# A change to a kernel

A Trainium2 kernel in raw Bass. Each change is traced through the code before it is run; then its result is given, and at the end why.

## The inputs

From the reference program:

~~~python
D_MODEL = 1024
BATCH = 1
SEQ = 1024
DEPTH = 1
PLE_DIM = 256
GRID_W = 64
H_DIFF = 4
DH_DIFF = 64
DV_DIFF = 2 * DH_DIFF
H_NA = 8
DH_NA = 64
WIN_R = 8
WIN_C = 16
N_BUCKETS = 32
MAX_DIST = 128
Q_BLOCK = 128
W_A = H_DIFF * DV_DIFF
W_B = H_NA * DH_NA
D_MIX = W_A + W_B
SPLITS = (
    2 * H_DIFF * DH_DIFF,
    2 * H_DIFF * DH_DIFF,
    W_A,
    W_A,
    W_B,
    W_B,
    W_B,
    W_B,
)
D_IN = sum(SPLITS)
EPS = 1e-6
NEG = -1e30
_first_inputs = first_inputs
_narrow_inputs = first_inputs
DEPTH_2 = 2
SSM_GROUP = 16
N_GROUPS = D_MODEL // SSM_GROUP
SSM_STATE = 64
DT_MIN = 1e-3
DT_MAX = 1e-1
N_HEADS = 8
QK_NOPE = 128
QK_ROPE = 64
V_HEAD = 128
Q_LORA = 384
KV_LORA = 256
ROPE_THETA = 10000.0
SM_SCALE = (QK_NOPE + QK_ROPE) ** -0.5
NEG_INF = -1e30
D_FF = 4 * D_MODEL
N_A_LAYERS = DEPTH_2 // 2
N_B_LAYERS = DEPTH_2 - N_A_LAYERS
DN_ALPHA = (2 * DEPTH_2) ** 0.25
DN_BETA = (8 * DEPTH_2) ** -0.25
LN_EPS = 1e-5
RMS_EPS = 1e-6
_drawn_inputs = setup_inputs
def setup_inputs(seed=0):
    out = dict(first_inputs(seed))
    for name, value in second_inputs(seed + 1).items():
        if name != "x":
            out[name + "_2"] = value
    return out
def setup_inputs(seed=0):
    import zlib
    import numpy as np
    out = dict(_drawn_inputs(seed))
    spreads = {}
    factors = {'ssm_lam_re_2': 8.0,
     'ssm_lam_im_2': 2.829,
     'ssm_log_dt_2': 2.872,
     'ssm_b_re_2': 3.937,
     'ssm_b_im_2': 3.941,
     'ssm_c_re_2': 4.003,
     'ssm_c_im_2': 3.935,
     'kv_norm_g_2': 8.0,
     'q_norm_g_2': 8.0}
    for name, (base, spread) in spreads.items():
        noise = np.random.default_rng([zlib.crc32(name.encode()), seed]).standard_normal(out[name].shape)
        drawn = base * np.exp(spread * noise) if base else spread * noise
        out[name] = __import__('jax').numpy.asarray(drawn.astype(out[name].dtype))
    for name, factor in factors.items():
        out[name] = (out[name] * factor).astype(out[name].dtype)
    return out
~~~

## The kernel

This version passes the check below. Parts that the changes do not touch are left out, as marked.

~~~python
from contextlib import ExitStack
import numpy as np
import concourse.bass as bass
from concourse import mybir
F32 = mybir.dt.float32
F32R = mybir.dt.float32r
I32 = mybir.dt.int32
ALU = mybir.AluOpType
ACT = mybir.ActivationFunctionType
AX_X = mybir.AxisListType.X
P = 128
SEQ = 1024
D = 1024
NT = SEQ // P
KT = D // P
HALF = 512
CH = 256
# ... lines 18 to 20 left out
NEG = -1e30
H_DIFF, DH = 4, 64
H_NA = 8
GRID_W, WIN_R, WIN_C = 64, 8, 16
LAM_INIT = 0.8 - 0.6
PLE = 256
N_GROUPS, GCH, NST = 64, 16, 64
# ... lines 28 to 30 left out
N_HEADS, NOPE, ROPE, VH = 8, 128, 64, 128
Q_LORA, KV_LORA = 384, 256
SM_SCALE = float((NOPE + ROPE) ** -0.5)
# ... lines 34 to 46 left out
        self.hi, self.lo = hi, lo
    def at(self, *idx):
        return Pair(self.hi[idx], self.lo[idx])
def f32(ap):
    return ap.bitcast(F32)
def mm3(nc, out, a, b, start, stop):
    nc.tensor.matmul(out, a.hi, b.hi, start=start, stop=False)
    nc.tensor.matmul(out, a.hi, b.lo, start=False, stop=False)
    return nc.tensor.matmul(out, a.lo, b.hi, start=False, stop=stop)
class Chip:
    def __init__(self, nc, ctx):
        self.nc, self.ctx, self.count = nc, ctx, 0
        self.ps = ctx.enter_context(nc.psum_tensor("banks", [P, 8, HALF], F32))
        self.strips = ctx.enter_context(nc.semaphore("bias_strips_written"))
        self.edges = ctx.enter_context(nc.semaphore("grid_strips_written"))
        self.ident = self.at("ident", 206, [P, P])
# ... lines 63 to 66 left out
    def at(self, name, kb, shape, dt=F32):
        self.count += 1
        return self.nc.alloc_sbuf_tensor_at(f"{name}_{self.count}", shape, dt, offset=int(BASE + kb * KB))
    def pair(self, name, kb, shape):
        size = 4 * int(np.prod(shape[1:])) / KB
        return Pair(self.at(name + "_hi", kb, shape, F32R), self.at(name + "_lo", kb + size, shape, F32R))
USED = []
def sems(nc, ctx, prefix, names):
    made = [nc.alloc_semaphore(name=f"{prefix}_{n}") for n in names.split()]
    USED.extend(made)
    return made
# ... lines 78 to 84 left out
def stage_constants(nc, chip, io, x, x_rows, x_tiles):
    with ExitStack() as ctx:
        s_load, s_set, s_sel, s_mm, s_v, s_e, s_st, s_pad, s_rpb = sems(nc, ctx, "c", "load set sel mm v e st pad rpb")
        lamv = chip.at("lamv", 10, [1, 4, DH])
        prod = chip.at("lamprod", 11, [1, 2, DH])
# ... lines 90 to 161 left out
def stage_norm_transpose(nc, chip, tag, x, dst, token_order, kind, gain=None, shift=None, source=None, tiles=None,
# ... lines 163 to 165 left out
    with ExitStack() as ctx:
        s_g, s_stat, s_rstd, s_half, s_norm, s_t, s_hi, s_lo, s_ch, s_out = sems(
# ... lines 168 to 201 left out
        def _(dve):
            ticks = [0]
            def link(ins):
                ticks[0] += 1
                ins.then_inc(s_ch, 1)
                dve.wait_ge(s_ch, ticks[0])
# ... lines 208 to 230 left out
            def low_parts(j):
                for u, (jj, q) in enumerate(quads):
# ... lines 233 to 236 left out
                    src = chip.ps[0:cw, u % 8, 0:w * P].rearrange("p (k c) -> p k c", k=w)
                    hi, lo = (view(t, j, q, w) for t in (dst.hi, dst.lo))
# ... lines 239 to 278 left out
        def _(act):
            if dst is None:
                return
            for u, (j, q) in enumerate(quads):
                w = min(4, nk - q)
                act.wait_ge(s_t, u + 1)
                src = chip.ps[0:cw, u % 8, 0:w * P].rearrange("p (k c) -> p k c", k=w)
# ... lines 286 to 295 left out
    def __init__(self, nc, chip, ctx, tag, kb, kt, cols, sources, per=1):
        self.nc, self.kt, self.cols, self.sources, self.per = nc, kt, cols, sources, per
# ... lines 298 to 300 left out
        self.landed, self.hi, self.split, self.held = sems(nc, ctx, tag, "landed hi split held")
        self.begun = False
    def load(self, eng, n, first=False):
        if not first:
            eng.wait_ge(self.split, n)
        for dst, src in self.sources(self.raw, n):
# ... lines 307 to 339 left out
def stage_project(nc, chip, io, tag, ws, xt, gq, gk, qk, v, y, ycol):
    with ExitStack() as ctx:
# ... lines 342 to 395 left out
        def _(act):
# ... lines 397 to 399 left out
            with act.Fori(0, 2) as i:
                def root(u):
                    act.wait_ge(s_ms, i * 8 + (u + 3))
                    act.wait_ge(s_qk, i * 8 + (u + 3))
                    nc.scalar.activation(rinv[:, u % 2, :], chip.ps[:, 4 + u % 4, :], ACT.Sqrt,
                                         bias=chip.eps[:, :]).then_inc(s_rms, 1)
# ... lines 406 to 412 left out
            for u in range(4 * NT):
                act.wait_ge(s_mm, 16 + u + 1)
                c, t = (u // NT) % 2, u % NT
                src = chip.ps[:, u % 8, 0:CH]
# ... lines 417 to 445 left out
def stage_diff_attention(nc, chip, io, qk, v, y):
    SW = STRIP_W
    with ExitStack() as ctx:
# ... lines 449 to 454 left out
        at = chip.at("probsT", 191, [P, 2, SEQ])
        gain = chip.at("subgain", 199, [P, HALF])
        junk = chip.at("junk", 201, [P, P])
        mx = chip.at("mx", 201.5, [P, 2, 2])
# ... lines 459 to 492 left out
        def _(pe):
# ... lines 494 to 497 left out
            with pe.Fori(0, 2) as i:
                def scores(u):
                    e, t = u // NT, u % NT
                    pe.wait_ge(s_qz, i * 4 + 2 * e + 2)
                    for c in range(2):
                        pe.wait_ge(s_add, i * (2 * U) + (2 * u + c + 1))
                        for h in range(2):
                            last = nc.tensor.matmul(
                                chip.ps[:, 2 * c + h, :], qz[:, e, c, t * P:(t + 1) * P],
                                qk[:, 1, bass.ds(i * 2 + e, 1), h * HALF:(h + 1) * HALF].rearrange("p a n -> p (a n)"),
                                start=True, stop=True)
                        last.then_inc(s_sc, 1)
# ... lines 510 to 534 left out
        def _(act):
            act.wait_ge(s_z0, 1)
            with act.Fori(0, 2) as i:
# ... lines 538 to 545 left out
                def expo(u):
                    act.wait_ge(s_nm, i * U + (u + 1))
                    for c in range(2):
                        nc.scalar.activation(s[:, u % 2, c, :], s[:, u % 2, c, :], ACT.Exp, bias=mx[:, u % 2, c:c + 1],
                                             accum_out=z[:, u % 2, c:c + 1]).then_inc(s_exp, 1)
# ... lines 551 to 620 left out
def stage_neighbourhood(nc, chip, io, qk, v, y):
    ROWS0 = 6
    SW, IW = 14 * GRID_W, 10 * GRID_W
    reach = {0: (0, 4, 6), 1: (0, 4, 4), 6: (4, 4, 2), 7: (4, 4, 0)}
    with ExitStack() as ctx:
        s_str = sems(nc, ctx, "nastrip", "0 1")
        (s_mask, s_z0, s_qz, s_bias, s_sc, s_add, s_nm, s_exp, s_r, s_t, s_ta, s_td, s_o, s_out, s_m2, s_held) = sems(
            nc, ctx, "na", "mask z0 qz bias sc add nm exp r t ta td o out m2 held")
        edge = chip.at("edge", 144, [P, 2, SW])
        inner = chip.at("inner", 151, [P, 2, IW])
        mask = chip.at("mask", 156, [P, GRID_W + IW])
        qz = chip.at("qz", 159, [P, 2, SEQ])
        s = chip.at("scores", 167, [P, 2, IW])
        at = chip.at("probsT", 172, [P, 2, IW])
        mx = chip.at("mx", 177, [P, 2, 1])
# ... lines 636 to 639 left out
        def keys(t):
            first, n, col = reach.get(t, (t - 2, 5, None))
# ... lines 642 to 668 left out
        def _(pe):
# ... lines 670 to 673 left out
            with pe.Fori(0, H_NA // 2) as i:
                def scores(u):
                    e, t = u // NT, u % NT
                    first, n, _ = keys(t)
                    pe.wait_ge(s_qz, i * 2 + e + 1)
                    pe.wait_ge(s_add, i * U + (u + 1))
                    for c0, w in ((0, HALF), (HALF, P))[:1 + (n == 5)]:
                        last = nc.tensor.matmul(
                            chip.ps[:, 2 * (u % 2) + c0 // HALF, 0:w], qz[:, e, t * P:(t + 1) * P],
                            qk[:, 1, bass.ds(i, 1), first * P + c0:first * P + c0 + w].rearrange("p a n -> p (a n)"),
                            start=True, stop=True)
                    last.then_inc(s_sc, 1)
# ... lines 686 to 694 left out
                def values(u):
                    e = u // NT
                    first, n, _ = keys(u % NT)
# ... lines 698 to 713 left out
        def _(act):
            act.wait_ge(s_z0, 1)
            with act.Fori(0, H_NA // 2) as i:
# ... lines 717 to 722 left out
                def expo(u):
                    w = keys(u % NT)[1] * P
                    act.wait_ge(s_nm, i * U + (u + 1))
                    nc.scalar.activation(s[:, u % 2, 0:w], s[:, u % 2, 0:w], ACT.Exp, bias=mx[:, u % 2, :],
                                         accum_out=z[:, u % 2, :]).then_inc(s_exp, 1)
# ... lines 728 to 735 left out
        def _(dve):
            with dve.Fori(0, H_NA // 2) as i:
                def biased(u):
                    e, t = u // NT, u % NT
                    first, n, row = keys(t)
# ... lines 741 to 743 left out
                    bias = inner[:, e, :] if row is None else edge[:, e, row * GRID_W:row * GRID_W + w]
                    src = chip.ps[:, 2 * (u % 2):2 * (u % 2) + 2, :].rearrange("p a n -> p (a n)")[:, 0:w]
# ... lines 746 to 772 left out
def stage_product(nc, chip, io, tag, ws, act_pair, stride, x, x_scale, load_x=None):
    chunks = D // CH
    with ExitStack() as ctx:
# ... lines 776 to 784 left out
        def _(pe):
            pe.sem_inc(s_ev, 8)
            with pe.Fori(0, chunks // 2) as i:
                for b in range(2):
                    pe.wait_ge(ws.split, i * 2 + (b + 1))
                    for t in range(NT):
                        pe.wait_ge(s_ev, i * (2 * NT) + (b * NT + t + 1))
                        for k in range(KT):
                            cols = [strided_columns(a, k, t) if stride else a[:, k, t * P:(t + 1) * P]
# ... lines 794 to 815 left out
def embedding_stream(nc, chip, io):
    KP = PLE // P
    wg = io["w_ple_gate"].rearrange("(k p) n -> p k n", p=P)
    wp = io["w_ple_proj"].rearrange("(k p) n -> p k n", p=P)
# ... lines 820 to 822 left out
def stage_gated_embedding(nc, chip, io, ws, xt, pt, x):
    KP = PLE // P
    chunks = D // CH
    with ExitStack() as ctx:
        s_mm, s_sig, s_pr, s_ev = sems(nc, ctx, "ge", "mm sig pr ev")
# ... lines 828 to 868 left out
        at = chip.at
# ... lines 870 to 877 left out
def stage_s5_tables(nc, chip, io, t):
    with ExitStack() as ctx:
        s_ld, s_tr, s_v, s_e = sems(nc, ctx, "t5", "ld tr v e")
# ... lines 881 to 922 left out
        def _(dve):
            ticks = [0]
            def link(ins):
                ticks[0] += 1
                ins.then_inc(s_v, 1)
                dve.wait_ge(s_v, ticks[0])
# ... lines 929 to 1005 left out
            for c in range(2):
                for n in range(2):
                    for h in range(2):
                        src = chip.ps[NST * h:NST * h + NST, 4 + 2 * c + n, :].rearrange("p (a q c) -> p a q c", q=2, c=GCH)
                        link(nc.vector.tensor_copy(t.c[c][NST * h:NST * h + NST, n * 16:(n + 1) * 16, :], src[:, :, h, :]))
def stage_s5(nc, chip, io, t, x, y):
    NB, PB, GB = 8, 4, 8
    with ExitStack() as ctx:
        (s_z, s_q, s_p, s_pt, s_ptc, s_kt, s_ktc, s_tm, s_xb, s_ut, s_uc, s_s, s_h, s_y, s_g, s_k, s_kp, s_bb, s_hz,
         s_dk, s_held, s_sr) = sems(
# ... lines 1016 to 1019 left out
        kt = chip.at("kt", 143, [GCH, GB, P])
# ... lines 1021 to 1027 left out
        diag = chip.at("diag", 179, [GCH, GB, GCH])
# ... lines 1029 to 1046 left out
        def _(sp):
            def body(b, e):
                sp.wait_ge(s_ktc, b + 2)
                sp.sem_inc(s_held, 1)
                sp.wait_ge(s_y, b + 1)
                sp.sem_inc(s_held, 1)
                for j in range(CL):
                    sp.dma_start(tm[e][GCH * j:GCH * j + GCH, :, GCH * j:P], kt[:, :, 0:P - GCH * j]).then_inc(s_tm, 16)
# ... lines 1055 to 1058 left out
        def _(pool):
# ... lines 1060 to 1064 left out
            def body(b, e):
                ops = [0]
                def tt(out, a, bb, op):
# ... lines 1068 to 1070 left out
                    pool.sem_inc(s_held, 1)
# ... lines 1072 to 1076 left out
                pool.sem_inc(s_held, 1)
# ... lines 1078 to 1084 left out
                pool.sem_inc(s_held, 1)
# ... lines 1086 to 1091 left out
                pool.sem_inc(s_held, 1)
# ... lines 1093 to 1095 left out
                nc.gpsimd.tensor_tensor(p[0][:, :, :, :], w[0], w[1], ALU.subtract).then_inc(s_p, 1)
                pool.wait_ge(s_p, b * 2 + 1)
                pool.sem_inc(s_held, 1)
                tt(w[0], bs[0], ar[1], ALU.mult)
                tt(w[1], bs[1], ar[0], ALU.mult)
                nc.gpsimd.tensor_tensor(p[1][:, :, :, :], w[0], w[1], ALU.add).then_inc(s_p, 1)
                pool.wait_ge(s_p, b * 2 + 2)
            turns(pool, body)
        @block.tensor
        def _(pe):
# ... lines 1106 to 1108 left out
            def front(b, e):
# ... lines 1110 to 1112 left out
                pe.sem_inc(s_held, 1)
# ... lines 1114 to 1127 left out
                pe.wait_ge(s_p, b * 2 + 2)
# ... lines 1129 to 1142 left out
            def back(b, e):
# ... lines 1144 to 1146 left out
                pe.sem_inc(s_held, 1)
# ... lines 1148 to 1158 left out
        def _(act):
            act.sem_inc(s_g, 2)
            act.sem_inc(s_uc, 2)
            def front(b, e):
                act.wait_ge(s_kt, b + 1)
                for c in range(2):
                    nc.scalar.activation(bbs[c][:, :, :], t.bb[c][:, bass.ds(b * PB, PB), :], ACT.Copy).then_inc(s_bb, 1)
                act.wait_ge(s_ut, b + 1)
                nc.scalar.activation(xb[:, :, :, :].rearrange("p g j c -> p j g c"),
                                     x[:, :, bass.ds(b * P, P)].rearrange("p j (g c) -> p j g c", c=GCH),
                                     ACT.Copy).then_inc(s_xb, 1)
                act.wait_ge(s_ut, b + 2)
                act.wait_ge(s_y, b + 1)
                for n in range(2):
                    nc.scalar.activation(u[e][:, 4 * n:4 * n + 4, :].rearrange("p g n -> p (g n)"), chip.ps[:, 4 + n, :],
                                         ACT.Copy).then_inc(s_uc, 1)
                act.wait_ge(s_pt, b + 2)
                act.wait_ge(s_s, b + 1)
                for c in range(2):
                    nc.scalar.activation(pt[c][:, :, :].rearrange("p a n -> p (a n)"), chip.ps[:, 6 + c, :],
                                         ACT.Copy).then_inc(s_ptc, 1)
# ... lines 1180 to 1187 left out
        def _(dve):
# ... lines 1189 to 1194 left out
            def body(b, e):
# ... lines 1196 to 1209 left out
                nc.vector.tensor_tensor(kt[:, :, 0:GCH], kt[:, :, 0:GCH], diag[:, :, :], ALU.add).then_inc(s_ktc, 1)
# ... lines 1211 to 1246 left out
def stage_glu(nc, chip, io, ws, yt, gt):
    with ExitStack() as ctx:
        s_mm, s_sig, s_pr, s_hi, s_lo = sems(nc, ctx, "glu", "mm sig pr hi lo")
        sig = chip.at("glusig", 200, [P, HALF])
        pr = chip.at("gluprod", 202, [P, 2, HALF])
# ... lines 1252 to 1259 left out
        def _(pe):
            pe.sem_inc(s_pr, 4)
            with pe.Fori(0, KT // 2) as i:
                for b in range(2):
                    pe.wait_ge(ws.split, i * 2 + (b + 1))
                    for h in range(2):
                        u = 2 * b + h
                        pe.wait_ge(s_pr, i * 4 + (u + 1))
# ... lines 1268 to 1274 left out
        def _(act):
            act.sem_inc(s_lo, 2)
            with act.Fori(0, KT // 2) as i:
                for u in range(4):
                    act.wait_ge(s_mm, i * 4 + (u + 1))
                    act.wait_ge(s_pr, i * 4 + (u + 4))
                    nc.scalar.activation(sig[:, :], chip.ps[:, 2 * u + 1, :], ACT.Sigmoid).then_inc(s_sig, 1)
                    act.wait_ge(s_pr, i * 4 + (u + 5))
                    hi = gt.hi[:, bass.ds(i * 2 + u // 2, 1), (u % 2) * HALF:(u % 2 + 1) * HALF]
                    nc.scalar.activation(hi.rearrange("p a n -> p (a n)"), pr[:, u % 2, :], ACT.Copy).then_inc(s_hi, 1)
        @block.vector
        def _(dve):
            with dve.Fori(0, KT // 2) as i:
                for u in range(4):
                    dve.wait_ge(s_sig, i * 4 + (u + 1))
                    dve.wait_ge(s_lo, i * 4 + (u + 1))
                    nc.vector.tensor_tensor(pr[:, u % 2, :], chip.ps[:, 2 * u, :], sig[:, :], ALU.mult).then_inc(s_pr, 1)
                    dve.wait_ge(s_hi, i * 4 + (u + 1))
                    hi, lo = (t[:, bass.ds(i * 2 + u // 2, 1), (u % 2) * HALF:(u % 2 + 1) * HALF].rearrange(
                        "p a n -> p (a n)") for t in (gt.hi, gt.lo))
                    nc.vector.tensor_tensor(lo, pr[:, u % 2, :], f32(hi), ALU.subtract).then_inc(s_lo, 1)
# ... lines 1296 to 1299 left out
def stage_mlp(nc, chip, tag, ws1, w2, xt, x):
# ... lines 1301 to 1303 left out
    with ExitStack() as ctx:
        ws2 = Stream(nc, chip, ctx, tag + "w2", 136, M, D, lambda raw, n: [
            (raw[:, :, :], w2_v[bass.ds(n, 1), :, :, :].rearrange("a p m n -> p (a m) n"))])
        s_m1, s_relu, s_sq, s_ahi, s_alo, s_m2, s_acc, s_fr = sems(nc, ctx, tag, "m1 relu sq ahi alo m2 acc fr")
# ... lines 1308 to 1355 left out
        def _(act):
            act.sem_inc(s_alo, 2)
            with act.Fori(0, NB // 2) as i:
                for b in range(2):
                    for u in range(U1):
# ... lines 1361 to 1365 left out
                        nc.scalar.activation(hidden(a.hi, u), r[:, u % 2, :], ACT.Copy).then_inc(s_ahi, 1)
        @block.vector
        def _(dve):
            with dve.Fori(0, NB // 2) as i:
                for b in range(2):
                    for u in range(U1):
# ... lines 1372 to 1374 left out
                        nc.vector.tensor_tensor(hidden(a.lo, u), r[:, u % 2, :], f32(hidden(a.hi, u)),
                                                ALU.subtract).then_inc(s_alo, 1)
# ... lines 1377 to 1381 left out
class LatentWeights:
    def __init__(self, nc, chip, io):
        self.nc, self.io = nc, io
        self.landed = sems(nc, None, "latld", "kv q")
        self.hi, self.split = sems(nc, None, "latw", "hi split")
        self.raw = [chip.at("kvraw", 96, [P, KT, KV_LORA + ROPE]), chip.at("qraw", 106, [P, KT, Q_LORA])]
        self.bufs = [chip.pair("kvp", 118, [P, KT, KV_LORA + ROPE]), chip.pair("qp", 138, [P, KT, Q_LORA])]
    def load(self, sp, n, first=True):
        for m, name in enumerate(("kv_w_a_2", "q_w_a_2")):
            sp.dma_start(self.raw[m][:, :, :], self.io[name].rearrange("(k p) n -> p k n", p=P)).then_inc(self.landed[m], 16)
    def do_split(self, pool, n, b):
        for m in range(2):
            pool.wait_ge(self.landed[m], 16)
            self.nc.gpsimd.tensor_copy(self.bufs[m].hi[:, :, :], self.raw[m][:, :, :]).then_inc(self.hi, 1)
            pool.wait_ge(self.hi, m + 1)
            self.nc.gpsimd.tensor_tensor(self.bufs[m].lo[:, :, :], self.raw[m][:, :, :], f32(self.bufs[m].hi[:, :, :]),
                                         ALU.subtract).then_inc(self.split, 1)
def stage_latents(nc, chip, io, weights, xt, ckv, krope, cq, cos, sin):
    with ExitStack() as ctx:
        wp = weights.bufs
        s_mm, s_ev, s_v, s_e, s_rt, s_sqd = sems(nc, ctx, "lat", "mm ev v e rt sqd")
# ... lines 1403 to 1410 left out
        rt = [chip.at(f"krt{n}", 170.25 + n / 8, [P, ROPE // 2]) for n in range(4)]
# ... lines 1412 to 1432 left out
        def _(act):
# ... lines 1434 to 1438 left out
            for n, (dst, width) in enumerate(((ckv, KV_LORA + ROPE), (cq, Q_LORA))):
                for t in range(NT):
                    act.wait_ge(s_mm, n * NT + t + 1)
                    nc.scalar.activation(dst[:, t, 0:width], chip.ps[:, t, 0:width], ACT.Copy).then_inc(s_ev, 1)
            act.wait_ge(s_v, LAT_ANG)
            nc.scalar.activation(sin[:, :, :], red[:, :, :], ACT.Sin).then_inc(s_e, 1)
            nc.scalar.activation(cos[:, :, :], red[:, :, :], ACT.Sin, scale=0.5).then_inc(s_e, 1)
        @block.vector
        def _(dve):
            ticks = [0]
            def link(ins):
                ticks[0] += 1
                ins.then_inc(s_v, 1)
                dve.wait_ge(s_v, ticks[0])
            dve.wait_ge(s_e, 64)
            link(nc.vector.tensor_copy(posf[:, :], post[:, :]))
            link(nc.vector.tensor_tensor(ang[:, :, :], posf[:, :].unsqueeze(2).to_broadcast([P, NT, ROPE // 2]),
                                         freq[:, :].unsqueeze(1).to_broadcast([P, NT, ROPE // 2]), ALU.mult))
            link(nc.vector.tensor_scalar(rq[:, :, :], ang[:, :, :], INV_2PI, ROUND_MAGIC, ALU.mult, ALU.add))
            link(nc.vector.tensor_scalar(rq[:, :, :], rq[:, :, :], -ROUND_MAGIC, None, ALU.add))
            src = ang
            for part in (PI_A, PI_B, PI_C):
                link(nc.vector.scalar_tensor_tensor(red[:, :, :], rq[:, :, :], -part, src[:, :, :], ALU.mult, ALU.add))
                src = red
# ... lines 1463 to 1465 left out
            link(nc.vector.tensor_tensor(cos[:, :, :], cos[:, :, :], cos[:, :, :], ALU.mult))
            link(nc.vector.tensor_scalar(cos[:, :, :], cos[:, :, :], -2.0, 1.0, ALU.mult, ALU.add))
# ... lines 1468 to 1471 left out
                                                   ALU.mult, ALU.add, var[:, n, t:t + 1]).then_inc(s_sqd, 1)
                    dve.wait_ge(s_sqd, n * NT + t + 1)
                link(nc.vector.tensor_scalar(var[:, n, :], var[:, n, :], 1.0 / width, EPS, ALU.mult, ALU.add))
                assert ticks[0] == LAT_VAR + n, ticks
            for t in range(NT):
                x1, x2 = (ckv[:, t, KV_LORA + 32 * h:KV_LORA + 32 * h + 32] for h in range(2))
                c, s_ = cos[:, t, :], sin[:, t, :]
                link(nc.vector.tensor_tensor(rt[0][:, :], x1, c, ALU.mult))
                link(nc.vector.tensor_tensor(rt[1][:, :], x2, s_, ALU.mult))
                link(nc.vector.tensor_tensor(rt[2][:, :], x1, s_, ALU.mult))
# ... lines 1482 to 1487 stand in the diff
                    link(nc.vector.scalar_tensor_tensor(dst[:, t, 0:width], dst[:, t, 0:width], var[:, n, t:t + 1],
                                                        gains[n][:, :], ALU.mult, ALU.mult))
def stage_attention(nc, chip, io, ckvt, cqt, kropet, cos, sin, ot):
    KQ, KV = Q_LORA // P, KV_LORA // P
    wkv_v = io["kv_w_b_2"].rearrange("(k p) n -> p k n", p=P)
# ... lines 1493 to 1514 stand in the diff
            def load(h):
                sp.dma_start(raw[0][:, :, :], wkv_v[:, :, bass.ds(h * KW, KW)]).then_inc(s_ld, 16)
                sp.dma_start(raw[1][:, :, :], wq_v[:, :, bass.ds(h * QW, QW)]).then_inc(s_ld, 16)
            load(0)
            with sp.Fori(1, N_HEADS) as h:
                sp.wait_ge(s_wsp, h * 2)
# ... lines 1521 to 1529 stand in the diff
                pool.wait_ge(s_pj, h * 4 + 4)
                pool.sem_inc(s_held, 1)
                for n in range(2):
                    nc.gpsimd.tensor_copy(wp[n].hi[:, :, :], raw[n][:, :, :]).then_inc(s_hi, 1)
                    pool.wait_ge(s_hi, h * 2 + n + 1)
                    nc.gpsimd.tensor_tensor(wp[n].lo[:, :, :], raw[n][:, :, :], f32(wp[n].hi[:, :, :]),
                                            ALU.subtract).then_inc(s_wsp, 1)
# ... lines 1537 to 1559 stand in the diff
                                   ckvt.at(slice(None), k, slice(half * HALF, half * HALF + HALF)), k == 0, k == KV - 1)
                last.then_inc(s_pj, 1)
                for half in range(2):
                    for k in range(KQ):
                        last = mm3(nc, chip.ps[:, 2 + half, :], wp[1].at(slice(None), k, slice(0, NOPE)),
# ... lines 1565 to 1604 stand in the diff
                    last.then_inc(s_o, 1)
# ... lines 1606 to 1683 stand in the diff
        chip = Chip(nc, ctx)
        x_rows = io["x"].rearrange("(p j) d -> p j d", j=NT)
        x_first = chip.at("x", 64, [P, NT, D])
        x_tiles = sems(nc, None, "x", " ".join(str(j) for j in range(NT)))
        stage_constants(nc, chip, io, x_first, x_rows, x_tiles)
        xt = chip.pair("xt", 0, [P, KT, SEQ])
        ws = project_stream(nc, chip, io, "pa", 0)
        stage_norm_transpose(nc, chip, "n1", x_first, xt, True, "rms", gain=io["norm_g"], tiles=x_tiles,
                             junk_kb=100, eps=EPS, ahead=ws)
        qk = chip.at("qk", 64, [P, 2, 4, SEQ])
        v = chip.at("v", 96, [P, NT, HALF])
        y = chip.at("y", 112, [P, NT, D])
        stage_project(nc, chip, io, "pa", ws, xt, io["q_norm_a"], io["k_norm_a"], qk, v, y, 0)
        stage_diff_attention(nc, chip, io, qk, v, y)
        ws = project_stream(nc, chip, io, "pb", 4 * HALF)
        stage_project(nc, chip, io, "pb", ws, xt, io["q_norm_b"], io["k_norm_b"], qk, v, y, HALF)
        stage_neighbourhood(nc, chip, io, qk, v, y)
        yt = chip.pair("yt", 0, [P, KT, SEQ])
        ws = product_stream(nc, chip, "wo", io["w_out"], 144)
        stage_norm_transpose(nc, chip, "n2", y, yt, False, None, ahead=ws)
        x = chip.at("x1", 64, [P, NT, D])
        stage_product(nc, chip, io, "wo", ws, yt, True, x, 1.0, load_x=x_rows)
        xt = chip.pair("x1t", 0, [P, KT, SEQ])
        ws = embedding_stream(nc, chip, io)
        stage_norm_transpose(nc, chip, "n3", x, xt, False, None, ahead=ws, parts="load")
        p_nat = chip.at("p", 96, [P, NT, PLE])
        pt = chip.pair("pt", 104, [P, PLE // P, SEQ])
        stage_norm_transpose(nc, chip, "n4", p_nat, pt, False, None, cols=PLE,
# ... lines 1712 to 1718 left out
        y5t = chip.pair("y5t", 96, [P, KT, SEQ])
        ws = glu_stream(nc, chip, io)
        stage_norm_transpose(nc, chip, "n5", y5, y5t, False, None, ahead=ws)
        gt = chip.pair("gt", 0, [P, KT, SEQ])
        stage_glu(nc, chip, io, ws, y5t, gt)
        stage_product(nc, chip, io, "so", product_stream(nc, chip, "so", io["ssm_w_out_2"], 96), gt, False, x, ALPHA)
        def norm(tag, name, layer, dst, order, rescale, **more):
            stage_norm_transpose(nc, chip, tag, x, dst, order, "ln", gain=io[f"{name}_g_2"][layer],
                                 shift=io[f"{name}_b_2"][layer], junk_kb=180, rescale=rescale, **more)
        ht = chip.pair("h1t", 0, [P, KT, SEQ])
        ws = mlp_stream(nc, chip, "f1", io["w_ff1_2"][0])
        norm("n6", "ln_mix", 0, ht, False, ALPHA, ahead=ws)
        stage_mlp(nc, chip, "f1", ws, io["w_ff2_2"][0], ht, x)
        ht = chip.pair("h2t", 0, [P, KT, SEQ])
        weights = LatentWeights(nc, chip, io)
# ... lines 1734 to 1749 stand in the diff
        stage_product(nc, chip, io, "ao", product_stream(nc, chip, "ao", io["attn_w_o_2"], 160), ot, True, x, 1.0)
        ht = chip.pair("h3t", 0, [P, KT, SEQ])
        ws = mlp_stream(nc, chip, "f2", io["w_ff1_2"][1])
        norm("n11", "ln_mix", 1, ht, False, ALPHA, ahead=ws)
        stage_mlp(nc, chip, "f2", ws, io["w_ff2_2"][1], ht, x)
        norm("n12", "ln_ffn", 1, None, False, None, store=io["out"].rearrange("(p j) d -> p j d", j=NT))
def t5_bucket(rel):
    n = abs(rel)
    edges = (8, 12, 16, 23, 32, 46, 64, 91)
    b = n if n < 8 else 7 + sum(n >= e for e in edges)
    return (16 if rel > 0 else 0) + b
def shape_constants():
    onehot = np.zeros((32, 2048), np.float32)
    for m in range(2 * SEQ - 1):
        onehot[t5_bucket(m - (SEQ - 1)), m] = 1.0
    c = np.arange(GRID_W)
    start = np.clip(c - WIN_C // 2, 0, GRID_W - WIN_C)
    col = np.where((c[None, :] >= start[:, None]) & (c[None, :] < start[:, None] + WIN_C), 0.0, NEG)
    inner = np.tile(col[None, :, None, :], (2, 1, 10, 1))
    inner[0, :, 8:] = NEG
    inner[1, :, 0] = NEG
    inner[1, :, 9] = NEG
    mask = np.concatenate([np.tile(col, (2, 1)), inner.reshape(P, -1)], axis=1).astype(np.float32)
    freq = (10000.0 ** (-np.arange(ROPE // 2, dtype=np.float32) / np.float32(ROPE // 2))).astype(np.float32)
    return {"c_onehot": onehot, "c_namask": mask, "c_freq": freq}
# ... lines 1775 to 1808 left out
~~~

## The check

Each version is built for the chip and then run in the instruction-level simulator with its race detector on. The run must end, and the outputs must be finite and agree with the reference within bounds. A version can fail by a data race, a semaphore race, a deadlock, NaN or inf, wrong values, a read of memory that it has not written, or a refusal by the build. The simulator fills memory that was never written with NaN and refuses most reads of bytes that still belong to an earlier tile.

## Change 1, to the kernel above

~~~diff
--- before.py
+++ after.py
@@ -1482,6 +1482,7 @@
                 link(nc.vector.tensor_tensor(rt[3][:, :], x2, c, ALU.mult))
                 link(nc.vector.tensor_tensor(krope[:, t, 0:32], rt[0][:, :], rt[1][:, :], ALU.subtract))
                 link(nc.vector.tensor_tensor(krope[:, t, 32:64], rt[2][:, :], rt[3][:, :], ALU.add))
+            link(nc.vector.tensor_copy(krope[:, :, ROPE:2 * ROPE], krope[:, :, 0:ROPE]))
             for n, (dst, width) in enumerate(((ckv, KV_LORA), (cq, Q_LORA))):
                 dve.wait_ge(s_rt, NT * (n + 1))
                 for t in range(NT):
@@ -1493,22 +1494,25 @@
     wq_v = io["q_w_b_2"].rearrange("(k p) n -> p k n", p=P)
     QW, KW = NOPE + ROPE, NOPE + VH
     with ExitStack() as ctx:
-        (s_ld, s_hi, s_wsp, s_pj, s_pa, s_pd, s_rk, s_qr, s_qrt, s_qrc, s_sc, s_mx, s_nm, s_ex, s_r, s_p, s_t, s_ta,
-         s_td, s_o, s_oh, s_ol, s_mask, s_held, s_d) = sems(
-            nc, ctx, "at", "ld hi wsp pj pa pd rk qr qrt qrc sc mx nm ex r p t ta td o oh ol mask held d")
+        (s_ld, s_hi, s_wsp, s_pj, s_ph, s_pl, s_pd, s_rk, s_qrt, s_qrh, s_qrl, s_sc, s_mx, s_nm, s_ex, s_r, s_dg,
+         s_t, s_ta, s_td, s_o, s_pr, s_oh, s_ol, s_mask, s_held, s_rz, s_rc) = sems(
+            nc, ctx, "at", "ld hi wsp pj ph pl pd rk qrt qrh qrl sc mx nm ex r dg t ta td o pr oh ol mask held rz rc")
         raw = [chip.at("kvw", 160, [P, KV, KW]), chip.at("qw", 162, [P, KQ, QW])]
-        wp = [chip.pair("kvwp", 164.5, [P, KV, KW]), chip.pair("qwp", 168.5, [P, KQ, QW])]
-        kt = chip.at("kt", 173, [P, SEQ])
-        qt = chip.at("qt", 177, [P, SEQ])
-        qrt = chip.at("qrt", 181, [ROPE, SEQ])
-        v = chip.at("v", 185, [P, NT, VH])
-        qr = chip.at("qr", 189, [P, NT, ROPE])
-        rt = [chip.at(f"rt{n}", 191 + n, [P, NT, ROPE // 2]) for n in range(4)]
-        mask = chip.at("causal", 195, [P, SEQ])
+        wp = [chip.pair("kvwp", 164.25, [P, KV, KW]), chip.pair("qwp", 168.25, [P, KQ, QW])]
+        kt = chip.pair("kt", 172.75, [P, SEQ])
+        qt = chip.pair("qt", 180.75, [P, SEQ])
+        qrt = chip.at("qrt", 188.75, [P, SEQ], F32R)
+        v = chip.at("v", 192.75, [P, NT, VH])
+        qr = chip.at("qr", 196.75, [P, NT, 2, ROPE])
+        mx = chip.at("mx", 200.75, [P, 2])
+        z = chip.at("z", 200.8125, [P, 2])
+        ones = chip.at("ones", 201, [P, P])
+        mask = chip.at("causal", 201.5, [P, P])
+        diag = chip.at("diag", 202, [P, 2, P])
+        prod = chip.at("prod", 203, [P, 2, VH])
+        rt = [chip.at(f"rt{n}", 48 + n, [P, NT, ROPE // 2]) for n in range(4)]
         s = chip.at("s", 48, [P, 2, SEQ])
         pt = chip.at("pt", 56, [P, 2, SEQ])
-        mx = chip.at("mx", 199, [P, 2])
-        z = chip.at("z", 199.25, [P, 2])
         block = ctx.enter_context(nc.Block())
         @block.sync
         def _(sp):
@@ -1521,9 +1525,10 @@
                 load(h)
         @block.gpsimd
         def _(pool):
+            nc.gpsimd.memset(ones[:, :], 1.0).then_inc(s_mask, 1)
             nc.gpsimd.memset(mask[:, :], 0.0).then_inc(s_mask, 1)
-            pool.wait_ge(s_mask, 1)
-            nc.gpsimd.affine_select(out=mask[:, SEQ - P:SEQ], in_=mask[:, SEQ - P:SEQ], compare_op=ALU.is_ge, fill=NEG,
+            pool.wait_ge(s_mask, 2)
+            nc.gpsimd.affine_select(out=mask[:, :], in_=mask[:, :], compare_op=ALU.is_ge, fill=NEG,
                                     base=0, pattern=[[-1, P]], channel_multiplier=1).then_inc(s_mask, 1)
             with pool.Fori(0, N_HEADS) as h:
                 pool.wait_ge(s_ld, h * 32 + 32)
@@ -1537,23 +1542,33 @@
         @block.tensor
         def _(pe):
             pe.sem_inc(s_pj, 4)
-            pe.sem_inc(s_ol, NT)
-            pe.sem_inc(s_mx, 2)
-            pe.sem_inc(s_ta, 1)
-            pe.sem_inc(s_td, 1)
+            pe.sem_inc(s_pr, NT)
+            pe.wait_ge(s_mask, 3)
             with pe.Fori(0, N_HEADS) as h:
-                def scores(t):
+                def scores(t, first=False):
                     w = (t + 1) * P
-                    pe.wait_ge(s_mx, h * NT + (t + 1))
                     for c0 in range(0, w, HALF):
                         n = min(HALF, w - c0)
                         out = chip.ps[:, 2 * (t % 2) + c0 // HALF, 0:n]
-                        nc.tensor.matmul(out, qt[:, t * P:t * P + P], kt[:, c0:c0 + n], start=True, stop=False)
-                        last = nc.tensor.matmul(out, qrt[:, t * P:t * P + P], kropet[0:ROPE, 0, c0:c0 + n],
-                                                start=False, stop=True)
+                        mm3(nc, out, qt.at(slice(None), slice(t * P, t * P + P)), kt.at(slice(None), slice(c0, c0 + n)),
+                            True, False)
+                        if first:
+                            pe.wait_ge(s_qrl, h * 2 + 2)
+                            pe.sem_inc(s_held, 1)
+                        own = c0 + n == w
+                        nc.tensor.matmul(out, qrt[:, t * P:t * P + P], kropet.hi[:, 0, c0:c0 + n], start=False, stop=False)
+                        last = nc.tensor.matmul(out, qrt[:, t * P:t * P + P], kropet.lo[:, 0, c0:c0 + n],
+                                                start=False, stop=not own)
+                        if own:
+                            last = nc.tensor.matmul(out[:, n - P:n], chip.ident[:, :], mask[:, :], start=False, stop=True)
                     last.then_inc(s_sc, 1)
                 pe.wait_ge(s_wsp, h * 2 + 2)
-                pe.wait_ge(s_ol, h * NT + NT)
+                pe.wait_ge(s_pr, h * NT + (NT - 1))
+                for t in range(NT):
+                    for k in range(KQ):
+                        last = mm3(nc, chip.ps[:, 6, t * ROPE:(t + 1) * ROPE], cqt.at(slice(None), k, slice(t * P, t * P + P)),
+                                   wp[1].at(slice(None), k, slice(NOPE, QW)), k == 0, k == KQ - 1)
+                last.then_inc(s_pj, 1)
                 for half in range(2):
                     for k in range(KV):
                         last = mm3(nc, chip.ps[:, half, :], wp[0].at(slice(None), k, slice(0, NOPE)),
@@ -1565,40 +1580,41 @@
                                    cqt.at(slice(None), k, slice(half * HALF, half * HALF + HALF)), k == 0, k == KQ - 1)
                 last.then_inc(s_pj, 1)
                 for t in range(NT):
-                    for k in range(KQ):
-                        last = mm3(nc, chip.ps[:, 6, t * ROPE:(t + 1) * ROPE], cqt.at(slice(None), k, slice(t * P, t * P + P)),
-                                   wp[1].at(slice(None), k, slice(NOPE, QW)), k == 0, k == KQ - 1)
-                last.then_inc(s_pj, 1)
-                for t in range(NT):
                     for k in range(KV):
                         last = mm3(nc, chip.ps[:, 4 + t // 4, (t % 4) * P:(t % 4 + 1) * P],
                                    ckvt.at(slice(None), k, slice(t * P, t * P + P)),
                                    wp[0].at(slice(None), k, slice(NOPE, KW)), k == 0, k == KV - 1)
                 last.then_inc(s_pj, 1)
-                pe.wait_ge(s_qr, h + 1)
+                pe.wait_ge(s_pr, h * NT + NT)
+                pe.wait_ge(s_rk, h * 8 + 8)
                 pe.sem_inc(s_held, 1)
                 for t in range(NT):
-                    last = nc.tensor.transpose(chip.ps[0:ROPE, 6 + t // 4, (t % 4) * P:(t % 4 + 1) * P],
-                                               qr[:, t, :], chip.ident[:, :])
+                    last = nc.tensor.transpose(chip.ps[:, 6 + t // 4, (t % 4) * P:(t % 4 + 1) * P],
+                                               qr[:, t, :, :].rearrange("p a r -> p (a r)"), chip.ident[:, :])
                 last.then_inc(s_qrt, 1)
-                pe.wait_ge(s_qrc, h * 2 + 2)
-                pe.wait_ge(s_pa, h * 4 + 4)
+                pe.wait_ge(s_pl, h * 4 + 4)
+                pe.sem_inc(s_held, 1)
+                scores(0, first=True)
+                scores(1)
                 pe.wait_ge(s_pd, h * 2 + 2)
-                scores(0)
                 for t in range(NT):
-                    if t + 1 < NT:
-                        scores(t + 1)
-                    pe.wait_ge(s_p, h * NT + t + 1)
-                    pe.wait_ge(s_ta, h * NT + (t + 1))
-                    pe.wait_ge(s_td, h * NT + (t + 1))
+                    pe.wait_ge(s_ex, h * NT + t + 1)
+                    pe.sem_inc(s_held, 1)
                     for n in range(t + 1):
                         last = nc.tensor.transpose(chip.ps[:, 4 + n // 4, (n % 4) * P:(n % 4 + 1) * P],
                                                    s[:, t % 2, n * P:(n + 1) * P], chip.ident[:, :])
                     last.then_inc(s_t, 1)
-                    pe.wait_ge(s_ta, h * NT + (t + 2))
-                    pe.wait_ge(s_td, h * NT + (t + 2))
+                    if t + 2 < NT:
+                        scores(t + 2)
                     if t >= 2:
-                        pe.wait_ge(s_ol, h * NT + (t + 7))
+                        pe.wait_ge(s_pr, h * NT + (t + 7))
+                    pe.wait_ge(s_dg, h * NT + t + 1)
+                    pe.sem_inc(s_held, 1)
+                    nc.tensor.matmul(chip.ps[:, 6 + t % 2, P:2 * P], ones[:, :], diag[:, t % 2, :], start=True,
+                                     stop=True).then_inc(s_rz, 1)
+                    pe.wait_ge(s_ta, h * NT + t + 1)
+                    pe.wait_ge(s_td, h * NT + t + 1)
+                    pe.sem_inc(s_held, 1)
                     for n in range(t + 1):
                         last = nc.tensor.matmul(chip.ps[:, 6 + t % 2, 0:P], v[:, n, :], pt[:, t % 2, n * P:(n + 1) * P],
                                                 start=n == 0, stop=n == t)
@@ -1606,78 +1622,104 @@
         @block.scalar
         def _(act):
             with act.Fori(0, N_HEADS) as h:
-                act.wait_ge(s_pj, h * 4 + 5)
-                for half in range(2):
-                    nc.scalar.activation(kt[:, half * HALF:(half + 1) * HALF], chip.ps[:, half, :], ACT.Copy).then_inc(s_pa, 1)
                 act.wait_ge(s_pj, h * 4 + 6)
                 for half in range(2):
-                    nc.scalar.activation(qt[:, half * HALF:(half + 1) * HALF], chip.ps[:, 2 + half, :], ACT.Copy,
-                                         scale=SM_SCALE).then_inc(s_pa, 1)
+                    nc.scalar.activation(kt.hi[:, half * HALF:(half + 1) * HALF], chip.ps[:, half, :],
+                                         ACT.Copy).then_inc(s_ph, 1)
+                act.wait_ge(s_pj, h * 4 + 7)
+                for half in range(2):
+                    nc.scalar.activation(qt.hi[:, half * HALF:(half + 1) * HALF], chip.ps[:, 2 + half, :], ACT.Copy,
+                                         scale=SM_SCALE).then_inc(s_ph, 1)
                 act.wait_ge(s_qrt, h + 1)
                 for half in range(2):
-                    nc.scalar.activation(qrt[:, half * HALF:(half + 1) * HALF], chip.ps[0:ROPE, 6 + half, :], ACT.Copy,
-                                         scale=SM_SCALE).then_inc(s_qrc, 1)
+                    nc.scalar.activation(qrt[:, half * HALF:(half + 1) * HALF], chip.ps[:, 6 + half, :], ACT.Copy,
+                                         scale=SM_SCALE).then_inc(s_qrh, 1)
                 def expo(t):
                     w = (t + 1) * P
                     act.wait_ge(s_nm, h * NT + t + 1)
-                    nc.scalar.activation(s[:, t % 2, 0:w], s[:, t % 2, 0:w], ACT.Exp, bias=mx[:, t % 2:t % 2 + 1],
+                    src = chip.ps[:, 2 * (t % 2):2 * (t % 2) + 2, :].rearrange("p a n -> p (a n)")[:, 0:w]
+                    nc.scalar.activation(s[:, t % 2, 0:w], src, ACT.Exp, bias=mx[:, t % 2:t % 2 + 1],
                                          accum_out=z[:, t % 2:t % 2 + 1]).then_inc(s_ex, 1)
                 expo(0)
+                expo(1)
                 for t in range(NT):
-                    if t + 1 < NT:
-                        expo(t + 1)
                     w = min(t + 1, 4) * P
                     act.wait_ge(s_t, h * NT + t + 1)
                     nc.scalar.activation(pt[:, t % 2, 0:w], chip.ps[:, 4, 0:w], ACT.Copy).then_inc(s_ta, 1)
-                    act.wait_ge(s_o, h * NT + t + 1)
+                    if t + 2 < NT:
+                        expo(t + 2)
+                    act.wait_ge(s_pr, h * NT + (t + 9))
                     nc.scalar.activation(ot.hi[:, bass.ds(h, 1), t * P:t * P + P].rearrange("p a n -> p (a n)"),
-                                         chip.ps[:, 6 + t % 2, 0:P], ACT.Copy).then_inc(s_oh, 1)
+                                         prod[:, t % 2, :], ACT.Copy).then_inc(s_oh, 1)
         @block.vector
         def _(dve):
-            dve.wait_ge(s_mask, 2)
             with dve.Fori(0, N_HEADS) as h:
-                dve.wait_ge(s_pj, h * 4 + 7)
+                dve.wait_ge(s_pj, h * 4 + 5)
                 q = chip.ps[:, 6, :].rearrange("p (t r) -> p t r", r=ROPE)
                 for n, (a, b) in enumerate(((0, cos), (1, sin), (0, sin), (1, cos))):
                     nc.vector.tensor_tensor(rt[n][:, :, :], q[:, :, a * 32:a * 32 + 32], b[:, :, :],
                                             ALU.mult).then_inc(s_rk, 1)
-                dve.wait_ge(s_rk, h * 6 + 4)
-                nc.vector.tensor_tensor(qr[:, :, 0:32], rt[0][:, :, :], rt[1][:, :, :], ALU.subtract).then_inc(s_rk, 1)
-                nc.vector.tensor_tensor(qr[:, :, 32:64], rt[2][:, :, :], rt[3][:, :, :], ALU.add).then_inc(s_rk, 1)
-                dve.wait_ge(s_rk, h * 6 + 6)
-                dve.sem_inc(s_qr, 1)
+                dve.wait_ge(s_rk, h * 8 + 4)
+                for a in range(2):
+                    nc.vector.tensor_tensor(qr[:, :, a, 0:32], rt[0][:, :, :], rt[1][:, :, :], ALU.subtract).then_inc(s_rk, 1)
+                    nc.vector.tensor_tensor(qr[:, :, a, 32:64], rt[2][:, :, :], rt[3][:, :, :], ALU.add).then_inc(s_rk, 1)
+                for half in range(2):
+                    cols = slice(half * HALF, (half + 1) * HALF)
+                    dve.wait_ge(s_ph, h * 4 + half + 1)
+                    nc.vector.tensor_tensor(kt.lo[:, cols], chip.ps[:, half, :], f32(kt.hi[:, cols]),
+                                            ALU.subtract).then_inc(s_pl, 1)
+                for half in range(2):
+                    cols = slice(half * HALF, (half + 1) * HALF)
+                    dve.wait_ge(s_ph, h * 4 + half + 3)
+                    nc.vector.scalar_tensor_tensor(qt.lo[:, cols], chip.ps[:, 2 + half, :], SM_SCALE, f32(qt.hi[:, cols]),
+                                                   ALU.mult, ALU.subtract).then_inc(s_pl, 1)
+                for half in range(2):
+                    cols = slice(half * HALF, (half + 1) * HALF)
+                    dve.wait_ge(s_qrh, h * 2 + half + 1)
+                    nc.vector.scalar_tensor_tensor(qrt[ROPE:P, cols], chip.ps[ROPE:P, 6 + half, :], SM_SCALE,
+                                                   f32(qrt[ROPE:P, cols]), ALU.mult, ALU.subtract).then_inc(s_qrl, 1)
                 dve.wait_ge(s_pj, h * 4 + 8)
                 for half in range(2):
                     nc.vector.tensor_copy(v[:, 4 * half:4 * half + 4, :].rearrange("p t n -> p (t n)"),
                                           chip.ps[:, 4 + half, :]).then_inc(s_pd, 1)
-                def masked(t):
+                def maximum(t):
                     w = (t + 1) * P
                     dve.wait_ge(s_sc, h * NT + t + 1)
                     src = chip.ps[:, 2 * (t % 2):2 * (t % 2) + 2, :].rearrange("p a n -> p (a n)")[:, 0:w]
                     dve.sem_inc(s_held, 1)
-                    nc.vector.tensor_tensor_reduce(s[:, t % 2, 0:w], src, mask[:, SEQ - w:SEQ], 1.0, 2 * NEG,
-                                                   ALU.add, ALU.max, mx[:, t % 2:t % 2 + 1]).then_inc(s_mx, 1)
-                    dve.wait_ge(s_mx, h * NT + (t + 3))
+                    nc.vector.reduce_max(mx[:, t % 2:t % 2 + 1], src, axis=mybir.AxisListType.X).then_inc(s_mx, 1)
+                    dve.wait_ge(s_mx, h * NT + t + 1)
                     nc.vector.tensor_scalar(mx[:, t % 2:t % 2 + 1], mx[:, t % 2:t % 2 + 1], -1.0, None,
                                             ALU.mult).then_inc(s_nm, 1)
-                masked(0)
+                def low_part(t):
+                    dve.wait_ge(s_oh, h * NT + t + 1)
+                    hi, lo = (o[:, bass.ds(h, 1), t * P:t * P + P].rearrange("p a n -> p (a n)") for o in (ot.hi, ot.lo))
+                    nc.vector.tensor_tensor(lo, prod[:, t % 2, :], f32(hi), ALU.subtract).then_inc(s_ol, 1)
+                maximum(0)
+                maximum(1)
                 for t in range(NT):
                     w = (t + 1) * P
                     dve.wait_ge(s_ex, h * NT + t + 1)
                     nc.vector.reciprocal(z[:, t % 2:t % 2 + 1], z[:, t % 2:t % 2 + 1]).then_inc(s_r, 1)
                     dve.wait_ge(s_r, h * NT + t + 1)
-                    nc.vector.tensor_scalar(s[:, t % 2, 0:w], s[:, t % 2, 0:w], z[:, t % 2:t % 2 + 1], None,
-                                            ALU.mult).then_inc(s_p, 1)
-                    if t + 1 < NT:
-                        masked(t + 1)
+                    nc.vector.tensor_scalar(diag[:, t % 2, :], chip.ident[:, :], z[:, t % 2:t % 2 + 1], None,
+                                            ALU.mult).then_inc(s_dg, 1)
                     dve.wait_ge(s_t, h * NT + t + 1)
                     if t >= 4:
                         nc.vector.tensor_copy(pt[:, t % 2, HALF:w], chip.ps[:, 5, 0:w - HALF]).then_inc(s_td, 1)
                     else:
                         dve.sem_inc(s_td, 1)
-                    dve.wait_ge(s_oh, h * NT + t + 1)
-                    hi, lo = (o[:, bass.ds(h, 1), t * P:t * P + P].rearrange("p a n -> p (a n)") for o in (ot.hi, ot.lo))
-                    nc.vector.tensor_tensor(lo, chip.ps[:, 6 + t % 2, 0:P], f32(hi), ALU.subtract).then_inc(s_ol, 1)
+                    if t:
+                        low_part(t - 1)
+                    if t + 2 < NT:
+                        maximum(t + 2)
+                    dve.wait_ge(s_rz, h * NT + t + 1)
+                    nc.vector.tensor_copy(prod[:, t % 2, :], chip.ps[:, 6 + t % 2, P:2 * P]).then_inc(s_rc, 1)
+                    dve.wait_ge(s_rc, h * NT + t + 1)
+                    dve.wait_ge(s_o, h * NT + t + 1)
+                    nc.vector.tensor_tensor(prod[:, t % 2, :], prod[:, t % 2, :], chip.ps[:, 6 + t % 2, 0:P],
+                                            ALU.mult).then_inc(s_pr, 1)
+                low_part(NT - 1)
 LAT_ANG, LAT_VAR = 8, 11
 def build(nc, io):
     with ExitStack() as ctx:
@@ -1734,16 +1776,16 @@
         norm("n7", "ln_ffn", 0, ht, True, ALPHA, ahead=weights)
         ckv = chip.at("ckv", 172, [P, NT, KV_LORA + ROPE])
         cq = chip.at("cq", 182, [P, NT, Q_LORA])
-        krope = chip.at("krope", 194, [P, NT, ROPE])
-        cos = chip.at("cos", 200, [P, NT, ROPE // 2])
-        sin = chip.at("sin", 201, [P, NT, ROPE // 2])
+        krope = chip.at("krope", 194, [P, NT, 2 * ROPE])
+        cos = chip.at("cos", 204, [P, NT, ROPE // 2])
+        sin = chip.at("sin", 205, [P, NT, ROPE // 2])
         stage_latents(nc, chip, io, weights, ht, ckv, krope, cq, cos, sin)
         cqt = chip.pair("cqt", 0, [P, Q_LORA // P, SEQ])
         ckvt = chip.pair("ckvt", 24, [P, KV_LORA // P, SEQ])
-        kropet = chip.at("kropet", 40, [P, 1, SEQ])
+        kropet = chip.pair("kropet", 40, [P, 1, SEQ])
         stage_norm_transpose(nc, chip, "n8", cq, cqt, False, None, cols=Q_LORA)
         stage_norm_transpose(nc, chip, "n9", ckv, ckvt, False, None, cols=KV_LORA)
-        stage_norm_transpose(nc, chip, "n10", krope, kropet, False, None, cols=ROPE)
+        stage_norm_transpose(nc, chip, "n10", krope, kropet, False, None, cols=2 * ROPE)
         ot = chip.pair("ot", 96, [P, N_HEADS, SEQ])
         recycle(nc)
         stage_attention(nc, chip, io, ckvt, cqt, kropet, cos, sin, ot)
~~~

### Trace

1. The diff, hunk by hunk.
- Latents: one linked `tensor_copy` duplicates `krope` columns 0:64 into 64:128.
- Attention setup: new semaphores. `kt`, `qt` become pairs, `qrt` is F32R on 128 partitions, `qr` is doubled. `ones`, `diag`, `prod` are new, `mask` is [P, P], and `rt` moves to 48.
- Pool: fills `ones`, builds one mask block.
- PE: the rope projection goes first. Scores use `mm3`, two rope matmuls and a mask matmul (banks 0-3). An `rz` matmul goes to bank 6 + t % 2, columns P:2P.
- ACT: hi parts, Exp straight from PSUM, `ot.hi` from `prod`.
- DVE: lo parts, `maximum`, `diag`, `prod`, `low_part`.
- Top: `krope` 4 KiB, `cos`/`sin` at 204/205, `kropet` a pair, n10 with 128 columns.

2. SBUF in KiB. `raw` covers 160-164.25, `wp` 164.25-172.75, `kt` ends at 180.75, `qt` at 188.75, `qrt` at 192.75, `v` at 196.75, `qr` at 200.75. `mx` and `z` are 64 bytes apart, `ones` starts at 201, `mask` at 201.5, `diag` at 202, and `prod` fills 203-204. `cos` and `sin` then end at 206, where `ident` starts. `kropet` fills 40-48 and `s` starts at 48. Nothing collides here. The positions of some latents temporaries are left out.

3. `krope` copy: the link before it waits for both rotations. The copied halves are disjoint. The assertion `ticks[0] == LAT_VAR + n` sits before the rope loop, so its count does not move.

4. Does `rt` at 48-52 overwrite live `s[:, 0, :]`? DVE writes it after `s_pj >= 4h+5`, signalled by a PE matmul issued after the previous head's transposes. The Trainium skill's TensorE page says matmuls complete in program order. ACT rewrites the slot only after `s_qrt`, and PE issued that only after `s_rk >= 8h+8`. Both directions close.

5. Projection counts. `s_pj` starts at 4 and reaches 4h+5 (rope), +6 (kt), +7 (qt), +8 (v). DVE waits for 5 and 8, ACT for 6 and 7, Pool for 4h+4. At h=0 these are 5, 6, 7, 8. `s_rk` grows by 4+4 = 8 a head. `s_ph` and `s_pl` grow by 4, `s_qrh` and `s_qrl` by 2. All waits fit.

6. Rope values. `qr` holds two copies, so the transpose fills 128 rows. ACT writes scaled hi to all rows, then DVE turns rows 64:128 into the low part. `kropet` rows 64:128 repeat the key, so the two matmuls form (hi+lo)·(khi+klo). The DVE operation has one PSUM and one SBUF input, both starting at partition 64. The first scores wait for `s_qrl >= 2h+2`, which follows `s_qrh`.

7. Mask. `ones` gives 1, the memset 2, the select 3, and PE waits for 3. Identity times `mask` adds 0 or -1e30 at `out[:, n - P:n]`. For t=4 the chunks are 512 and 128 columns, and only the second gets it; for t=3 it is columns 384:512. The final `stop` covers only 128 columns, while the PSUM page says `last_mm` has no observable effect on hardware.

8. Does `s_pr` protect banks 6 and 7? It starts at 8. The next head waits for 8h+7, so t=6 (bank 6) is consumed, then for 8h+8 before the transposes to bank 7. Inside the loop at t=2 PE waits for 8h+9, i.e. `prod` of t=0. At t=7 it waits for 8h+14, i.e. t=5. ACT waits for 8h+t+9, which is `prod(t)`. All correct.

9. Deadlock? Take t=3. DVE `low_part(2)` needs `s_oh` 8h+3. ACT reaches it after `expo(4)`, whose maximum DVE ran in iteration 2. `maximum(5)` needs `scores(5)`, which PE issues right after transposes(3), before any wait on `s_pr` or `s_dg`. `rz(3)` then needs `prod(1)` and `diag(3)`, both done. No cycle appears. At t=6 and 7 the guards drop scores, expo and maximum together.

10. Slots. `expo(t+2)` overwrites `s[t%2]` after ACT waited for `s_t` of t. `mx[t%2]` is rewritten after `s_ex` of t. `z[t%2]` is rewritten after `s_nm` of t+2, which comes behind the `diag` read in DVE's FIFO. `diag[t%2]` is rewritten two trips after `s_rz`. `prod[t%2]` is rewritten after `low_part(t-1)`, and so after `s_oh` of t-2. The copy into `prod` is waited for through `s_rc`. These close.

11. Normalisation: ones.T times diag gives 1/z[q] on every partition. Multiplying the [value, query] result by it is right. The multiply reads one PSUM tensor.

12. Bank sharing between `rz` and values. PE issues `nc.tensor.matmul(chip.ps[:, 6 + t % 2, P:2 * P], ...)` with `s_rz`, then waits only for `s_ta` and `s_td` before writing `chip.ps[:, 6 + t % 2, 0:P]`. DVE waits for `s_rz` and runs `tensor_copy(prod[:, t % 2, :], chip.ps[:, 6 + t % 2, P:2 * P])`. What keeps the copy away from the values matmuls? `s_rc` is incremented by the copy, but only DVE waits for it. `s_td` is incremented before `low_part`, `maximum` and the copy, so it does not cover the copy. `s_o` gates only the multiply.

13. By hand at t=0: DVE increments `s_td` to 8h+1, runs `maximum(2)`, and waits for `s_rz`. PE issues `rz`, finds `s_td` and perhaps `s_ta` reached, and starts values in bank 6. The copy starts on the same `s_rz`, so both use bank 6, all four quadrants. At t=7 DVE has no maximum, `rz(7)` releases the copy, and eight fp32 matmuls write bank 7 beside it. The bytes differ (0:P against P:2P), so a byte-only comparison sees nothing. The Trainium skill's PSUM page says a TensorE write and a VectorE read of one bank and quadrant at once raise a collision even at disjoint columns, and that the guard must be by bank.

14. Could `start=True` of the values harm the `rz` data? It clears bits only, and the data stay readable. Values are therefore right unless the collision itself counts.

15. Other bank pairs. In the tile loop ACT reads bank 4 and DVE bank 5. DVE reads kt/qt banks only after ACT's copy of that half. PE returns to banks 0-3 after `s_pl` or `s_ex`. Those are ordered.

16. Weighing. Arithmetic, counts, space and progress all close. One fault is left, the unordered DVE copy against the PE values matmuls in bank 6 + t % 2, met first in head 0. It is a race by bank and not by byte. If the detector takes banks as its unit, the forecast is a PSUM bank conflict; if it takes only bytes, the version passes. The check counts bank conflicts as races, so the forecast leans to that.

Verdict before the run: it fails with a data race (chance of passing: 42 in 100).

### Result

The version failed with a data race.

~~~text
PsumBankConflict: PSUM bank conflict (core 0): DVE READ(banks) and the earlier PE WRITE(banks) both use PSUM bank 6, partitions 0-31, and nothing orders them: the earlier instruction is PE instruction #11594 and engine DVE is only synchronized with PE instructions through #11593.
Prior Instruction I-13708 :  PE Matmult out=[dt.float32@banks_set+3072:[[4096, 128], [1, 128]]] in=[dt.float32@pt_264_13423_set:[[2048, 128], [1, 128]], dt.float32@v_251_13410_set:[[1024, 128], [1, 128]]] start_tensor_calc=True stop_tensor_calc=True tile_size=(128, 128) tile_position=(0, 0)  update:S[at_o]++1
Current Instruction I-14155 : DVE TensorCopy wait:S[at_rz]>=R[DVE_tmp_14127] out=[dt.float32@prod_258_13417_set:[[256, 128], [1, 128]]] in=[dt.float32@banks_set+3200:[[4096, 128], [1, 128]]]  update:S[at_rc]++1
~~~

## Trying a fix

Step 12 found this fault. The DVE TensorCopy gated by `at_rz` reads bank 6 at `banks_set+3200` while PE #11594, at `+3072`, is unordered; PE is covered only through #11593. PE must wait for this tile's `s_rc` before values, which covers both banks.

~~~diff
--- before.py
+++ after.py
@@ -1613,4 +1613,5 @@
                     nc.tensor.matmul(chip.ps[:, 6 + t % 2, P:2 * P], ones[:, :], diag[:, t % 2, :], start=True,
                                      stop=True).then_inc(s_rz, 1)
+                    pe.wait_ge(s_rc, h * NT + t + 1)
                     pe.wait_ge(s_ta, h * NT + t + 1)
                     pe.wait_ge(s_td, h * NT + t + 1)
~~~

The copy raises `s_rc` once a tile, to 8h+t+1, so every values group now follows its read. Before the copy DVE needs `scores(t+2)`, transposes and `rz(t)`, all issued before the new wait, and `low_part(t-1)` needs only the previous tile, so no cycle forms. The next `s_rc` increment follows the next `rz`, behind this wait. No space changes. The remaining risk is a later fault in the head loop or wrong values that the first stop hid. Chance of passing: 88 in 100.

The patched version passed the check.

The pass confirms that the copy against the values matmuls was the fault, and that nothing behind it stopped the check; the patched version was not run on a chip. The patch cures the fault. It gives up one overlap: the values matmuls of t now also wait for `low_part(t - 1)` and `maximum(t + 2)`, which DVE runs before the copy. The try says that `low_part(t - 1)` needs only the previous tile. Its wait on `s_oh` also stands behind `expo(t + 1)` in ACT's queue, but `maximum(t + 1)` ran in DVE's previous iteration, so still no cycle forms. No part of the change is lost. Moving DVE's wait for `s_o` ahead of the copy would order the same pair from the reader's side, and `start=True` of the values matmul leaves the `rz` data in place.

## Why change 1 failed

The deciding rule is that two engines on one bank and quadrant need an order even at disjoint columns. It stands in the message and in the Trainium skill's PSUM page. Before the change, inside the tile loop, bank 6 + t % 2 held only the values result. ACT waited for `s_o` before it read it, DVE followed through `s_oh`, and PE waited for `s_ol` before it wrote the bank again. By that page a chip would be harmed when the two overlap: status 1004 and mostly wrong read data.

The trace in hindsight. The forecast was right, and for the real cause. Steps 12 and 13 decided it: they name the copy against the values matmuls, the `s_td` increment that comes too early, and the t = 0 case in bank 6. The result settles the doubt left in steps 13, 14 and 16: the detector works by bank, since columns 0:P and P:2P of bank 6 were refused. Step 2 left the positions of some latents temporaries open because their lines are left out. The trace named no second fault. The patched version keeps the layout, mask and rope code of steps 2 to 11, and its pass supports those closures in the simulator only.

To carry over. When a change puts a second matmul result into a PSUM bank that another engine reads, check that the read waits for the last matmul PE may issue into that bank before a wait that covers this read, not only for the matmul whose columns it reads.
